# Two attention-MLP layers, then modulated FFNs around an SSD and latent-attention mixer

A Trainium2 kernel in Tile, and a series of changes to it. Each change is traced through the code, then its result is given.

The kernel carries 256 tokens as two tiles of 128 through two attention and MLP layers, then through modulated feed-forward blocks and a mixer that joins state-space and latent-attention branches. Weights stream through `plan`: `load_ahead` starts DMAs into `raw` tiles, and `prepare` splits each slab except those for `ada_step` into a high and a low F32R half, so `part` forms each product with three matmuls into PSUM. Norm chains, attention heads and the two `ssd` branches are Python generators that `tick` advances between slabs, so their instructions are interleaved with the main matmuls. Tiles come from tagged pools with fixed slot counts (`BUFS`). Tile orders reads, writes and slot reuse, and serves the tiles of a tag in the order of their first writes.

## The inputs

The reference program's inputs, by name, type and shape:

~~~text
x: float32 [1, 256, 1024]
attn_norm: float32 [2, 1024]
moba_w_qkv: float32 [1, 1024, 3072]
fox_w_q: float32 [1, 1024, 1024]
w_o: float32 [2, 1024, 1024]
kv_norm: float32 [1024]
w_kv: float32 [1024, 2048]
w_f: float32 [1024, 16]
b_f: float32 [16]
mlp_norm: float32 [2, 1024]
w_up: float32 [2, 1024, 4096]
w_down: float32 [2, 4096, 1024]
final_norm: float32 [1024]
c_2: float32 [1, 1024]
positions_2: int32 [1, 256]
w_ada_2: float32 [1, 1024, 9216]
b_ada_2: float32 [1, 9216]
norm_ffn1_2: float32 [1, 1024]
ffn1_w_gate_2: float32 [1, 1024, 2816]
ffn1_w_up_2: float32 [1, 1024, 2816]
ffn1_w_down_2: float32 [1, 2816, 1024]
norm_mix_2: float32 [1, 1024]
w_in_2: float32 [1, 1024, 3248]
conv_w_2: float32 [1, 4, 1536]
conv_b_2: float32 [1, 1536]
dt_bias_2: float32 [1, 16]
a_log_2: float32 [1, 16]
d_skip_2: float32 [1, 16]
ssd_norm_w_2: float32 [1, 1024]
q_norm_w_2: float32 [1, 384]
w_uq_2: float32 [1, 384, 768]
kv_norm_w_2: float32 [1, 256]
w_ukv_2: float32 [1, 256, 1536]
mla_norm_w_2: float32 [1, 1024]
w_out_2: float32 [1, 2048, 1024]
norm_ffn2_2: float32 [1, 1024]
ffn2_w_gate_2: float32 [1, 1024, 2816]
ffn2_w_up_2: float32 [1, 1024, 2816]
ffn2_w_down_2: float32 [1, 2816, 1024]
norm_final_2: float32 [1024]
~~~

## The kernel

This version passes the check below. Parts that the changes do not touch are left out, as marked.

~~~python
import math
from contextlib import ExitStack
import concourse.bass as bass
import concourse.tile as tile
from concourse import mybir
from concourse._compat import with_exitstack
from concourse.bass_isa import ReduceOp
F32 = mybir.dt.float32
F32R = mybir.dt.float32r
I32 = mybir.dt.int32
AF = mybir.ActivationFunctionType
OP = mybir.AluOpType
AX = mybir.AxisListType
S = 256
D = 1024
H = 16
NEG = -1e30
EPS = 1e-6
TP = 128
F2 = 2816
D_CONV = 1536
INV_FREQ = [10000.0 ** (-i / 16.0) for i in range(16)]
@with_exitstack
def kernel_body(ctx: ExitStack, tc: tile.TileContext, a: dict, out: bass.AP):
    nc = tc.nc
    PE, ACT, DVE, POOL = nc.tensor, nc.scalar, nc.vector, nc.gpsimd
    def pool(name, bufs, **kw):
        return ctx.enter_context(tc.tile_pool(name=name, bufs=bufs, **kw))
    WB, RB = 5, 5
# ... lines 30 to 43 left out
    def acc_ps(shape=(TP, 512)):
        return psa.tile(list(shape), F32, tag="acc", name="acc")
    def mm_ps(shape=(TP, 512)):
        return psm.tile(list(shape), F32, tag="mm", name="mm")
    BUFS = {"x": 4, "q": 12, "m": 10, "ra": 3, "rb": 6, "pr": 3, "pT": 4, "gm": 3, "rr": 1}
    def sb(tag, shape=(TP, 512), dt=F32, name=None):
        return s2.tile(list(shape), dt, tag=tag, name=name or tag, bufs=BUFS[tag])
    def big(shape=(TP, D), name="b", dt=F32):
        return b4.tile(list(shape), dt, tag="b", name=name)
    def tt(shape, name="t", dt=F32):
        return tiny.tile(list(shape), dt, tag="t", name=name)
    def f(ap):
        return ap.bitcast(F32)
    def tok(t):
        return slice(t * TP, (t + 1) * TP)
    def cols(s):
        return slice(s * 512, (s + 1) * 512)
    sides = []
    def start(gen):
        s = [gen, 1]
        sides.append(s)
        return s
    def advance(s):
        try:
            s[1] = next(s[0]) or 1
        except StopIteration:
            sides.remove(s)
    def tick():
        for s in list(sides):
            s[1] -= 1
            if s[1] <= 0:
                advance(s)
    def finish(*some):
        while any(s in sides for s in some):
            for s in some:
                if s in sides:
                    advance(s)
    def after_all(*some):
        while any(s in sides for s in some):
            yield 1
    plan = []
    ready = {}
    at = {"dma": 0, "prep": 0, "live": 0}
    ada_order = [(None, j, half, kk) for j in range(9) for half in range(2) for kk in range(4)]
    mixed = {"rate": 0.0, "due": 0.0}
    hold = []
    midway, second = [], []
    on_pool = set()
    def slab(w, r0, nk, c0, n, gain=None, m=None, early=0, spare=False):
        m = m or max(1, 1024 // n)
        got = []
        for k in range(0, nk, m):
            j = min(m, nk - k)
            plan.append((w, r0 + k * TP, j, c0, n, None if gain is None else gain[k:k + j],
                         len(got) < early, spare))
            got.append(len(plan) - 1)
            mixed["due"] += mixed["rate"]
            if mixed["due"] >= 1 and ada_order:
                mixed["due"] -= 1
                plan.append(ada_order.pop(0))
        return got
    def load_ahead(most=RB):
        while at["dma"] < min(len(plan), at["prep"] + most):
            e = plan[at["dma"]]
            if e[0] is None:
                j, half, kk = e[1:]
                raw = rawp.tile([TP, 2, 512], F32, tag="raw", name="raw")
                src = a["w_ada_2"][0, kk * 256:(kk + 1) * 256, j * D + half * 512:j * D + half * 512 + 512]
            else:
                w, r, m, c0, n = e[:5]
                raw = rawp.tile([TP, m, n], F32, tag="raw", name="raw")
# ... lines 115 to 123 left out
    def prepare():
        i = at["prep"]
        raw, e = ready.pop(i), plan[i]
        at["prep"] += 1
        if e[0] is None:
            ada_step(raw, *e[1:])
            return
        m, n, gain = e[2], e[4], e[5]
        if e[6]:
            ready[i] = []
            for k in range(m):
                hi, lo = pair("q", (TP, n))
                ACT.copy(hi, raw[:, k])
                DVE.tensor_tensor(lo, raw[:, k], f(hi), op=OP.subtract)
                ready[i].append((hi, lo))
            return
        if e[7]:
            hi, lo = (sb("x", (TP, m, n), F32R, name=x) for x in ("wh", "wl"))
        else:
            hi = whp.tile([TP, m, n], F32R, tag="wh", name="wh")
            lo = whp.tile([TP, m, n], F32R, tag="wl", name="wl")
        if gain is None:
            ACT.copy(hi, raw)
            (POOL if i in on_pool else DVE).tensor_tensor(lo, raw, f(hi), op=OP.subtract)
        else:
            for k in range(m):
                ACT.mul(hi[:, k], raw[:, k], gain[k])
                DVE.scalar_tensor_tensor(out=lo[:, k], in0=raw[:, k], scalar=gain[k], in1=f(hi[:, k]),
                                         op0=OP.mult, op1=OP.subtract)
                if midway:
                    midway.pop()()
        ready[i] = [(hi[:, k], lo[:, k]) for k in range(m)]
        at["live"] += not e[7]
    def take(i):
        load_ahead()
        more = 0 if hold else 2 if i else 1
        while at["prep"] < len(plan):
            e = plan[at["prep"]]
            if at["prep"] > i:
                own = e[0] is not None and (e[6] or e[7])
                if not more or not (own or at["live"] < WB):
                    break
                more -= e[0] is not None and not own
            prepare()
            load_ahead()
        return ready[i]
    def done(i):
        ready.pop(i)
        if not (plan[i][6] or plan[i][7]):
            at["live"] -= 1
    def by_t(xT, t):
        return [(x[0][:, j, tok(t)], x[1][:, j, tok(t)]) for x in xT for j in range(4)]
    def part(p, xs, ws, first, last):
        for n, ((xh, xl), (wh, wl)) in enumerate(zip(xs, ws)):
            PE.matmul(p, lhsT=xh, rhs=wh, start=first and n == 0, stop=False)
            PE.matmul(p, lhsT=xh, rhs=wl, start=False, stop=False)
            PE.matmul(p, lhsT=xl, rhs=wh, start=False, stop=last and n == len(ws) - 1)
    def by_token(idx, xs, ps, first=True, last=True, token_first=False, after=None, before=None):
        at_k = [sum(plan[i][2] for i in idx[:n]) for n in range(len(idx))]
        order = [(n, t) for t in range(2) for n in range(len(idx))] if token_first else \
            [(n, t) for n in range(len(idx)) for t in range(2)]
        for n, t in order:
            if before is not None:
                before(t, at_k[n])
            ws = take(idx[n])
            part(ps[t], xs(t)[at_k[n]:at_k[n] + len(ws)], ws, first and n == 0,
                 last(t, n) if callable(last) else last and n == len(idx) - 1)
            if t == 1:
                done(idx[n])
            if after is not None and n == len(idx) - 1:
                after(t)
            tick()
    def by_feature(idx, xT, ps, before=None):
        k = 0
        for i in idx:
# ... lines 199 to 213 left out
    def pair(tag, shape=(TP, 512)):
        return sb(tag, shape, F32R, tag + "h"), sb(tag, shape, F32R, tag + "l")
    def split(hi, lo, src):
        ACT.copy(hi, src)
        DVE.tensor_tensor(lo, src, f(hi), op=OP.subtract)
    def transposed_into(hi, lo, blocks):
        p = mm_ps((TP, len(blocks), TP))
        for j, b in enumerate(blocks):
            PE.transpose(p[:, j, :], b, ident)
        split(hi, lo, p)
    def blocks(x, n=4):
        return [x[:, k * TP:(k + 1) * TP] for k in range(n)]
    def transposed(bl, tag):
        hi, lo = pair(tag, (TP, len(bl), TP))
        transposed_into(hi, lo, bl)
        return [(hi[:, j, :], lo[:, j, :]) for j in range(len(bl))]
    def new_xT():
        return [pair("x", (TP, 4, S)) for _ in range(2)]
    def into_xT(xT, t, s, bl):
        if not xT:
            xT += new_xT()
        hi, lo = xT[s]
        transposed_into(hi[:, :, tok(t)], lo[:, :, tok(t)], bl)
    def hidden_part(q):
        hi, lo = pair("m", (TP, 2, S))
        split(hi, lo, q)
        return [(hi[:, j, :], lo[:, j, :]) for j in range(2)]
    def by_block(hT):
        return lambda t: [(x[:, tok(t)], y[:, tok(t)]) for x, y in hT]
    def square_sum(ss, i, x, n):
        junk = sb("ra", name="junk")
        ACT.activation(out=junk[:, 0:x.shape[1]], in_=x, func=AF.Square, scale=n ** -0.5, accum_out=ss[:, i:i + 1])
    def mean_square(parts, n, eps=EPS):
        ss = tt((TP, 2), "ss")
        for i, x in enumerate(parts):
            square_sum(ss, i, x, n)
        return total(ss, len(parts), eps)
    def total(ss, n, eps):
        v = tt((TP, 1), "v")
        if n == 2:
            POOL.tensor_scalar(v, ss[:, 0:1], ss[:, 1:2], eps, op0=OP.add, op1=OP.add)
        else:
            POOL.tensor_scalar(v, ss[:, 0:1], eps, None, op0=OP.add)
        return v
    def rsqrt(v):
        y = tt((TP, 1), "y")
        POOL.tensor_tensor(y, v, minus_half, op=OP.pow)
        return y
    def warm(func):
        ACT.activation(out=tt((TP, 1), "warm"), in_=minus_half, func=func)
    def halves(x):
        return [x[:, 0:512], x[:, 512:1024]]
    def row_bc(src, n, dst, queue=None):
        (queue or nc.gpsimd).dma_start(dst, src.unsqueeze(0).to_broadcast([TP, n]))
        return dst
# ... lines 269 to 282 left out
    ident = const.tile([TP, TP], F32)
# ... lines 284 to 286 left out
    minus_half = const.tile([TP, 1], F32)
    POOL.memset(minus_half, -0.5)
    h = [res.tile([TP, D], F32, name=f"h{t}") for t in range(2)]
    def columns(n, parts, queue):
# ... lines 291 to 296 left out
        c = const.tile([TP, n], F32, name=f"cols{n}")
# ... lines 298 to 301 left out
    def col_list(c, i, n):
        return [c[:, i + k:i + k + 1] for k in range(n)]
    def keep_warm(n):
        p = mm_ps((TP, TP))
        for _ in range(n):
            PE.transpose(p, ident, ident)
# ... lines 308 to 311 left out
    cols1 = const.tile([TP, 24], F32)
    cols2 = const.tile([TP, 89], F32)
    g_mlp = [col_list(cols1, 0, 8), col_list(cols1, 8, 8)]
    g_kv = col_list(cols1, 16, 8)
    def plan_attention(qkv, w_o):
# ... lines 317 to 324 left out
        return ids
    def first_slabs(w, c0, n):
        return slab(w, 0, 6, c0, n, m=2, early=3)
    def plan_hidden(ups, w_down, cuts, rate, after=0, ahead=None, following=None):
        up, down = [], []
        for j in range(len(cuts) + 1):
# ... lines 331 to 344 left out
    MLP_CUTS = [(j * 512, 512) for j in range(8)]
    FFN_CUTS = [(0, 512), (2560, 256)] + [(j * 512, 512) for j in range(1, 5)]
# ... lines 347 to 356 left out
    X = {"dt": first["X"] + slab(w_in, 6 * TP, 2, 2560, 400), "ckv": slab(w_in, 0, 8, 2960, 288, m=2),
# ... lines 358 to 379 left out
    ones = const.tile([TP, TP], F32)
    POOL.memset(ones, 1.0)
    upper = const.tile([TP, TP], F32)
    POOL.affine_select(out=upper, in_=ones, pattern=[[1, TP]], compare_op=OP.is_ge,
                       fill=0.0, base=0, channel_multiplier=-1)
    after = const.tile([TP, TP], F32)
    POOL.affine_select(out=after, in_=ones, pattern=[[-1, TP]], compare_op=OP.is_gt,
                       fill=0.0, base=0, channel_multiplier=1)
    dist = const.tile([TP, S], F32)
# ... lines 389 to 391 left out
    mask = const.tile([TP, S], F32)
# ... lines 393 to 396 left out
    def ada_begin(n):
        acc = adap.tile([TP, 512], F32, tag="ada", name="ada")
# ... lines 399 to 402 left out
    def ada_step(raw, j, half, kk):
        n = 2 * j + half
        if kk == 0:
            if half == 0:
                ada[j] = dram.tile([1, D], F32, name=f"mod{j}")
# ... lines 408 to 422 left out
    def modulation(j):
        m = big(name="mod")
        nc.sync.dma_start(m, ada[j].to_broadcast([TP, D]))
        def gain():
            for s in range(2):
                g = row_bc(norm2[j // 3][cols(s)], 512, sb("rb", name="gn"), nc.sync)
                yield 6
                DVE.scalar_tensor_tensor(out=m[:, cols(s)], in0=m[:, cols(s)], scalar=1.0, in1=g,
                                         op0=OP.add, op1=OP.mult)
        if j % 3 == 1:
            start(gain())
        return m
    BY_HALF = (0, 0), (1, 0), (0, 1), (1, 1)
    PACE = [(3, 1, 3, 3, 8), (2, 1, 2, 4, 1), (3, 2, 3, 6, 2)]
    def attention(halves_, scores, biased, values, put, ready_v=lambda: True, pace=None, give=None):
        sc, pT = {}, {}
        spacing, waits = pace[0], pace[1:]
# ... lines 440 to 499 left out
    HALVES = [(0, 4, 0, 0), (0, 4, 0, 1), (1, 2, 0, 0), (1, 2, 0, 1), (1, 2, 4, 0), (1, 2, 4, 1)]
    def heads_attention(g, q, k, v, bias, mixT):
        mix = [None, None]
        def head(i, j):
            return HALVES[i][2] + HALVES[i][3] + 2 * j
        def scores(i):
# ... lines 506 to 517 left out
            return {i: got[0], i + 1: got[1]}
        def biased(i, pr, sc):
            t, nh = HALVES[i][:2]
            if bias is None:
# ... lines 522 to 528 left out
            for j in range(nh):
                hd = 8 * g + head(i, j)
                DVE.scalar_tensor_tensor(out=pr[:, j, :], in0=sc[:, j, :], scalar=bias["query"][:, t, hd:hd + 1], in1=mk,
                                         op0=OP.add, op1=OP.add)
        def give(i, pT):
            t, nh, h0, _ = HALVES[i]
            o = mm_ps((TP, nh, TP))
# ... lines 536 to 547 left out
        def run():
            yield 3
            yield from attention(HALVES, scores, biased, None, None, lambda: len(v) == 2, PACE[g], give)
        return run()
    def attention_layer(layer, ids, xT, vs, chains, next_chain):
        rstd, rrow = [], []
        def before(t, k):
            finish(chains[t][k // 4])
        rt = []
# ... lines 557 to 576 left out
        def values(g, v):
            ps = [acc_ps() for _ in range(2)]
            def before0(t, k):
                if g == 0:
                    before(t, k)
                    if t == 1 and second:
                        second.pop()()
                    if t == 1 and k == 4:
                        rt.append(start(roots(ps, v)))
                        if layer == 1:
                            start_bias()
            by_token(ids["v", g], lambda t: by_t(xT, t), ps, before=before0,
                     after=lambda t: g and evacuate(t, ps, v))
        def evacuate(t, ps, v):
            o = sb("q", name="vtok")
            ACT.mul(o, ps[t], rstd[t])
            v.append(o)
        def queries(n, g, before=()):
            ps = [acc_ps((TP, 2, S)) for _ in range(2)]
            by_feature(ids[n, g], xT, ps)
            finish(*before)
            got = []
            for p in ps:
                o = sb("q", (TP, 2, S), name=n + "T")
                DVE.scalar_tensor_tensor(out=o, in0=p, scalar=0.125 if n == "q" else 1.0,
                                         in1=rrow[0].unsqueeze(1).to_broadcast([TP, 2, S]), op0=OP.mult, op1=OP.mult)
                got.append(o)
            return got
# ... lines 605 to 609 left out
        def start_bias():
            fb.append(start(forget_bias(xT, rstd, bias)))
# ... lines 612 to 623 left out
        def last_mix(t):
            while len(mixT[1][t]) < 4:
                advance(chain1)
            return mixT[1][t]
        def update(t, s):
            DVE.tensor_tensor(h[t][:, cols(s)], acc[t][s], h[t][:, cols(s)], op=OP.add)
            next_chain(t, s)
        token_first([ids["o", 1, s] for s in range(2)], last_mix, acc, False, update, BY_HALF)
    def one_tile(ids, xs, acc, s):
        def products(t):
            n = 0
            for i in ids:
                ws = take(i)
                part(acc[t][s], xs(t)[n:n + len(ws)], ws, False, False)
                n += len(ws)
                if t == 1:
                    done(i)
                tick()
        products(0)
        return lambda: products(1)
    def token_first(ids, xs, acc, first, update, order=None, tail=None, rest=None):
        late = []
        for t, s in order or ((0, 0), (0, 1), (1, 0), (1, 1)):
            if rest is not None and (t, s) == (1, 0):
                rest()
            if tail is not None and (t, s) == (1, 1):
                tail(ids[s], xs(t))
                return
            n = 0
            for i in ids[s]:
                ws = take(i)
                part(acc[t][s], xs(t)[n:n + len(ws)], ws, first and n == 0, i == ids[s][-1])
                n += len(ws)
                if t == 1:
                    done(i)
                if i == ids[s][-1]:
                    if rest is not None and (t, s) == (1, 1):
                        late.append((t, s))
                    else:
                        update(t, s)
                    if (t, s) == (0, 1) and not order:
                        hold.append(True)
                tick()
        for t, s in late:
            update(t, s)
            tick()
    def raw_chain(xT, ss, vs, first):
# ... lines 671 to 690 left out
        def go(t, s):
            chains[t][s] = start(chain(t, s))
        return chains, go
    def residual_chain(first=False):
        xT, vs = [], [[], []]
        chains, go = raw_chain(xT, [None, None], vs, first)
        return xT, vs, chains, go
    def hidden(plans, cuts, up, update, order=None, tail=None):
        acc = [[None, None], [None, None]]
        made, rest = None, None
        ups, downs = plans
        for j in range(len(cuts) + 1):
            new = up(j, ups[j]) if j < len(cuts) else None
            if j == 1:
                acc = [[acc_ps() for _ in range(2)] for _ in range(2)]
            if 0 < j < len(cuts):
                for s in range(2):
                    if plan[downs[j - 1][s][0]][7]:
                        rest = one_tile(downs[j - 1][s], by_block(made), acc, s)
                        continue
                    apart = tail is not None and j == len(cuts) - 1 and s == 1
                    by_token(downs[j - 1][s], by_block(made), [acc[t][s] for t in range(2)], first=j == 1,
                             last=(lambda t, n: t == 1 and n == len(downs[j - 1][s]) - 1) if apart else False)
            elif j == len(cuts):
                if tail is not None:
                    update(1, 1, acc[1][1])
                token_first(downs[j - 1], by_block(made), acc, False, lambda t, s: update(t, s, acc[t][s]),
                            order, tail, rest)
            made = new
    def mlp(layer, plans, xT, vs, chains, next_chain, between=lambda j: None, order=BY_HALF):
        r2 = [None, None]
        def up(j, ids):
            between(j)
            ps = [mm_ps((TP, 2, S)) for _ in range(2)]
            def before(k):
                if j == 0:
                    finish(chains[0][k // 4], chains[1][k // 4])
            by_feature(ids[0], xT, ps, before)
            if j == 0:
                for t in range(2):
                    r2[t] = tt((TP, 1), "r2")
                    DVE.reciprocal(r2[t], vs[t][0])
            hT = []
            for p in ps:
                r = sb("ra", (TP, 2, S), name="relu")
                ACT.activation(out=r, in_=p, func=AF.Relu)
                q = sb("rb", (TP, 2, S), name="sq")
                ACT.activation(out=q, in_=r, func=AF.Square)
                hT += hidden_part(q)
            return hT
        def update(t, s, p):
            DVE.scalar_tensor_tensor(out=h[t][:, cols(s)], in0=p, scalar=r2[t], in1=h[t][:, cols(s)],
                                     op0=OP.mult, op1=OP.add)
            next_chain(t, s)
        hidden(plans, MLP_CUTS, up, update, order)
    def forget_bias(xT, rstd, bias):
        yield 2
# ... lines 748 to 783 left out
        bias["query"] = c = const.tile([TP, 2, H], F32, name="c")
        ACT.copy(c, p)
        bias["key"] = k = const.tile([TP, S], F32R, name="ck")
# ... lines 787 to 789 left out
    const_tiles = {n: const.tile([TP, H], F32, name=n) for n in ("bf_bc", "dtb_bc", "a_bc", "ds_bc")}
    bf_bc, dtb_bc, a_bc, ds_bc = const_tiles.values()
    c_act = const.tile([TP, 8], F32)
    b_ada = const.tile([TP, 256], F32)
    sin = const.tile([TP, 2, 16], F32)
    cos = const.tile([TP, 2, 16], F32)
    wf = [const.tile([TP, 8, H], F32R, name=n) for n in ("wfh", "wfl")]
# ... lines 797 to 808 left out
    def heads_of():
# ... lines 810 to 813 left out
        for g in range(2):
            x = big((TP, 8, TP), "of", F32R)
            POOL.tensor_copy(x, e[:, 8 * g:8 * g + 8].unsqueeze(2).to_broadcast([TP, 8, TP]))
            head_of.append(x)
    def setup():
        yield 8
        yield from fill_columns(cols1, [a["mlp_norm"].rearrange("l (k p) -> (l k) p", p=TP),
                                        a["kv_norm"].rearrange("(k p) -> k p", p=TP)])
        raw = sb("rb", (TP, 8, H), name="wf")
        nc.gpsimd.dma_start(raw, a["w_f"].rearrange("(k p) f -> p k f", p=TP))
        for n, t in (("b_f", bf_bc), ("dt_bias_2", dtb_bc), ("a_log_2", a_bc), ("d_skip_2", ds_bc)):
            row_bc(a[n] if n == "b_f" else a[n][0], H, t)
        POOL.tensor_tensor(raw, raw, cols1[:, 16:24].unsqueeze(2).to_broadcast([TP, 8, H]), op=OP.mult)
        POOL.tensor_copy(wf[0], raw)
        POOL.tensor_tensor(wf[1], raw, f(wf[0]), op=OP.subtract)
    def setup2():
# ... lines 830 to 856 left out
        DVE.scalar_tensor_tensor(out=ang, in0=ang, scalar=-1.0, in1=ang, op0=OP.mult, op1=OP.max)
        DVE.tensor_scalar(ang, ang, -1.0, math.pi / 2, op0=OP.mult, op1=OP.add)
        ACT.activation(out=cos, in_=ang, func=AF.Sin)
        ACT.activation(out=a_bc, in_=a_bc, func=AF.Exp)
    def modulated(xT, t, src, ys, r, shift):
        for s in range(2):
            DVE.scalar_tensor_tensor(out=ys[s], in0=src[s], scalar=r, in1=shift[:, cols(s)], op0=OP.mult, op1=OP.add)
        yield 8 if t else 4
        into_xT(xT, t, 0, blocks(ys[0]))
        yield 1
        into_xT(xT, t, 1, blocks(ys[1]))
    def add_gated(acc, t, c, gate):
        y = sb("ra", (TP, c.stop - c.start), name="gated")
        DVE.tensor_tensor(y, acc, gate[:, c], op=OP.mult)
        DVE.tensor_tensor(h[t][:, c], h[t][:, c], y, op=OP.add)
    def norm_chain(shift, gain):
        xT, ss, ys, chains = [], [None, None], [[], []], [None, None]
        def part(t, s):
            if s == 0:
                ss[t] = tt((TP, 2), "ss")
            square_sum(ss[t], s, h[t][:, cols(s)], D)
            y = sb("rb", name="hn")
            DVE.tensor_tensor(y, h[t][:, cols(s)], gain[:, cols(s)], op=OP.mult)
            ys[t].append(y)
            if s == 1:
                yield 1
                r = rsqrt(total(ss[t], 2, EPS))
                yield from modulated(xT, t, ys[t], ys[t], r, shift)
        def go(t, s):
            chains[t] = start(part(t, s))
        return xT, chains, go
    def two_norms_chain(fin, shift, gain):
        xT, ss, su, u, chains = [], [None, None], [None, None], [[], []], [None, None]
        def part(t, s):
            if s == 0:
                ss[t], su[t] = tt((TP, 2), "ss"), tt((TP, 2), "su")
            y = sb("rb", name="u")
            DVE.tensor_tensor(y, h[t][:, cols(s)], fin[:, cols(s)], op=OP.mult)
            square_sum(ss[t], s, h[t][:, cols(s)], D)
            square_sum(su[t], s, y, D)
            u[t].append(y)
            DVE.tensor_tensor(h[t][:, cols(s)], y, gain[:, cols(s)], op=OP.mult)
            if s == 1:
                yield 1
                v, w = tt((TP, 1), "v"), tt((TP, 1), "w")
                DVE.tensor_scalar(v, ss[t][:, 0:1], ss[t][:, 1:2], EPS, op0=OP.add, op1=OP.add)
                DVE.tensor_tensor(w, su[t][:, 0:1], su[t][:, 1:2], op=OP.add)
                DVE.scalar_tensor_tensor(out=w, in0=v, scalar=EPS, in1=w, op0=OP.mult, op1=OP.add)
                rr, r = rsqrt(w), rsqrt(v)
                yield from modulated(xT, t, halves(h[t]), [sb("rb", name="hn") for _ in range(2)], rr, shift)
                start(residual(t, r))
        def residual(t, r):
            yield 1
            for s in range(2):
                DVE.tensor_scalar(h[t][:, cols(s)], u[t][s], r, None, op0=OP.mult)
        def go(t, s):
            chains[t] = start(part(t, s))
        return xT, chains, go
    def ready_tokens(chains):
        def before(t, k):
            finish(chains[t])
            if t == 1:
                hold.clear()
        return before
    def ffn(plans, xT, chains, gate, next_chain, between, tail=None):
        pending = []
        def first_up(ids):
# ... lines 924 to 943 left out
        def up(j, ids):
            between(j)
            if j == 0:
                return first_up(ids)
            n = FFN_CUTS[j][1]
            ps = [mm_ps((TP, 2, S)) for _ in range(n // S)]
            by_feature(ids[0], xT, ps)
            sg = []
            for p in ps:
                x = sb("ra", (TP, 2, S), name="sg")
                ACT.activation(out=x, in_=p, func=AF.Silu)
                sg.append(x)
            if j == len(FFN_CUTS) - 1:
                warm(AF.Exp)
            ps = [mm_ps((TP, 2, S)) for _ in range(n // S)]
            by_feature(ids[1], xT, ps)
            finish(*pending)
            hT = []
            for x, p in zip(sg, ps):
                q = sb("rb", (TP, 2, S), name="gu")
                DVE.tensor_tensor(q, x, p, op=OP.mult)
                hT += hidden_part(q)
            return hT
        def update(t, s, p):
            add_gated(p, t, cols(s), gate() if callable(gate) else gate)
            next_chain(t, s)
        hidden(plans, FFN_CUTS, up, update, None, tail)
    def rope(dst, src, t, n):
        c, s = (x[:, t, :].unsqueeze(1).to_broadcast([TP, n, 16]) for x in (cos, sin))
        u1, u2 = src[:, :, 0:16], src[:, :, 16:32]
        m = [trp.tile([TP, n, 16], F32, tag="tr", name="tr") for _ in range(4)]
        for o, u, w in ((m[0], u1, c), (m[1], u2, s), (m[2], u2, c), (m[3], u1, s)):
            DVE.tensor_tensor(o, u, w, op=OP.mult)
        DVE.tensor_tensor(dst[:, :, 0:16], m[0], m[1], op=OP.subtract)
        DVE.tensor_tensor(dst[:, :, 16:32], m[2], m[3], op=OP.add)
# ... lines 979 to 985 left out
    def mixer(xT, chains, gate, next_chain, between):
        kern = [col_list(cols2, w * 12, 12) for w in range(4)]
        kbias = col_list(cols2, 48, 12)
        dtr = keep.tile([TP, 2, H], F32, name="dtr")
        dt = keep.tile([TP, 2, H], F32, name="dt")
        dA = keep.tile([TP, 2, H], F32, name="dA")
        decay = keep.tile([TP, H], F32, name="decay")
        ea = keep.tile([TP, H], F32, name="ea")
        kr = [keep.tile([TP, 32], F32, name=f"kr{t}") for t in range(2)]
        cqT, ckT, rq, rk = [[], []], [[], []], [None, None], [None, None]
        latent = []
        def steps():
            e = tt((TP, 2, H), "dte")
            DVE.scalar_tensor_tensor(out=e, in0=dtr, scalar=-1.0, in1=dtr, op0=OP.mult, op1=OP.min)
            ACT.activation(out=e, in_=e, func=AF.Exp)
            yield 4
            l1 = log1p_of(e, (TP, 2, H))
            DVE.scalar_tensor_tensor(out=dt, in0=dtr, scalar=0.0, in1=l1, op0=OP.max, op1=OP.add)
            DVE.scalar_tensor_tensor(out=dA, in0=dt, scalar=-1.0, in1=a_bc.unsqueeze(1).to_broadcast([TP, 2, H]),
                                     op0=OP.mult, op1=OP.mult)
            yield 8
            p = mm_ps((TP, 2, H))
            PE.matmul(p[:, 0, :], lhsT=after, rhs=dA[:, 0, :], start=True, stop=True)
            PE.matmul(p[:, 1, :], lhsT=upper, rhs=dA[:, 1, :], start=True, stop=True)
            ACT.activation(out=decay, in_=p[:, 0, :], func=AF.Exp)
            ACT.activation(out=ea, in_=p[:, 1, :], func=AF.Exp)
        def latent_chain(x, n, dst, r, t, eps_n):
            ss = tt((TP, 2), "ss")
            square_sum(ss, 0, x[:, 0:eps_n], eps_n)
            yield 4
            v = tt((TP, 1), "v")
            POOL.tensor_scalar(v, ss[:, 0:1], EPS, 96.0 if r is rq else 1.0, op0=OP.add, op1=OP.mult)
            r[t] = rsqrt(v)
            dst[t] += transposed(blocks(x, n), "m")
        def queries(t):
            DVE.tensor_tensor(dtr[:, t, :], ps1[t][:, 0:H], dtb_bc, op=OP.add)
            x = sb("rb", (TP, 384), name="cq")
            ACT.copy(x, ps1[t][:, H:400])
            latent.append(start(latent_chain(x, 3, cqT, rq, t, 384)))
            if t == 1:
                latent.append(start(steps()))
        def keys(t):
            x = sb("rb", (TP, 288), name="ckv")
            ACT.copy(x, ps2[t])
            latent.append(start(latent_chain(x, 2, ckT, rk, t, 256)))
            rope(kr[t].unsqueeze(1), x[:, 256:288].unsqueeze(1), t, 1)
        xs = lambda t: by_t(xT, t)
        ps1 = [acc_ps((TP, 400)) for _ in range(2)]
        by_token(X["dt"], xs, ps1, token_first=True, before=ready_tokens(chains), after=queries)
        ps2 = [acc_ps((TP, 288)) for _ in range(2)]
        by_token(X["ckv"], xs, ps2, after=keys)
        def conv(ps, c0, dsts):
            for i, (p, y) in enumerate(zip(ps, dsts)):
                for c in range(2):
                    cc = c0 + 2 * i + c
                    ACT.activation(out=y[:, c, :], in_=p[:, c, :], func=AF.Identity, scale=kern[3][cc], bias=kbias[cc])
                for c in range(2):
                    cc = c0 + 2 * i + c
                    for w in (2, 1, 0):
                        sh = 3 - w
                        DVE.scalar_tensor_tensor(out=y[:, c, sh:S], in0=p[:, c, 0:S - sh], scalar=kern[w][cc],
                                                 in1=y[:, c, sh:S], op0=OP.mult, op1=OP.add)
                    yield 1
                th = sb("ra", (TP, 2, S), name="th")
                ACT.activation(out=th, in_=y, func=AF.Tanh)
                DVE.scalar_tensor_tensor(out=y, in0=th, scalar=1.0, in1=y, op0=OP.add, op1=OP.mult)
        bT = sb("m", (TP, 2, S), name="bT")
        cT = sb("m", (TP, 2, S), name="cT")
        xs_tok, xdt = [[None, None], [None, None]], [[None, None], [None, None]]
        def by_head(x):
            return x.rearrange("p (h d) -> p h d", d=64)
        def inputs(g, ps):
# ... lines 1058 to 1106 left out
        def scores(i):
            t, nh, g = halves_[i]
            p = mm_ps((TP, nh, (t + 1) * TP))
            for j in range(nh):
                hf, hd = divmod(g + j, 4)
                for kb in range(t + 1):
                    PE.matmul(p[:, j, tok(kb)], lhsT=qT[t][hf][0:96, hd, :], rhs=kT[kb][hf][0:96, hd, :],
                              start=True, stop=True)
            return {i: p}
        def biased(i, pr, sc):
            t, nh, g = halves_[i]
            mk = (mask[:, TP:S] if t == 0 else mask).unsqueeze(1).to_broadcast([TP, nh, (t + 1) * TP])
            DVE.tensor_tensor(pr, sc, mk, op=OP.add)
        def values(i):
            t, nh, g = halves_[i]
            return [[v[kb][(g + j) // 4][:, (g + j) % 4, :] for kb in range(t + 1)] for j in range(nh)]
        ss = [tt((TP, 2), "ss") for _ in range(2)]
        norms = []
        def put(i, o, rs):
# ... lines 1126 to 1143 left out
        def latent_attention():
            yield from after_all(*heads)
            yield from attention(halves_, scores, biased, values, put, pace=PACE[2])
# ... lines 1147 to 1151 left out
        ps = [acc_ps((TP, 2, S)) for _ in range(2)]
        by_feature(X["xs", 1], xT, ps)
        def ssd(g):
            hs = slice(8 * g, 8 * g + 8)
            p = mm_ps((TP, TP))
            PE.transpose(p, bT[:, g, 0:TP], ident)
            bt = cbp.tile([TP, TP], F32, tag="cb", name="bt")
            ACT.copy(bt, p)
            cb = []
            for t in range(2):
                p = mm_ps((TP, TP))
                PE.matmul(p, lhsT=bT[:, g, tok(t)], rhs=cT[:, g, tok(t)], start=True, stop=True)
                x = cbp.tile([TP, TP], F32, tag="cb", name="cb")
                DVE.tensor_tensor(x, p, upper, op=OP.mult)
                cb.append(x)
            units = [(t, b) for t in range(2) for b in range(2)]
            ms = {}
            prev = None
            for s in range(len(units) + 2):
                if s < len(units):
                    t, b = units[s]
                    h0 = 8 * g + 4 * b
                    m = sb("gm", (TP, 4, TP))
                    POOL.tensor_tensor(m, after.unsqueeze(1).to_broadcast([TP, 4, TP]),
                                       dA[:, t, h0:h0 + 4].unsqueeze(2).to_broadcast([TP, 4, TP]), op=OP.mult)
                    ms[s] = m
                    if s == 0:
                        xd = sb("rb", name="xdd")
                        POOL.tensor_tensor(by_head(xd), by_head(xdt[0][g]),
                                           decay[:, hs].unsqueeze(2).to_broadcast([TP, 8, 64]), op=OP.mult)
                if s >= 2:
                    t, b = units[s - 2]
                    m, y = ms.pop(s - 2), xs_tok[t][g]
                    p = mm_ps((TP, 256))
                    for i in range(4):
                        c0 = (4 * b + i) * 64
                        PE.matmul(p[:, i * 64:(i + 1) * 64], lhsT=m[:, i, :], rhs=xdt[t][g][:, c0:c0 + 64],
                                  start=True, stop=True)
                    DVE.tensor_tensor(y[:, b * 256:(b + 1) * 256], y[:, b * 256:(b + 1) * 256], p, op=OP.add)
                if 1 <= s <= len(units):
                    t, b = units[s - 1]
                    m = ms[s - 1]
                    p = mm_ps((TP, 4, TP))
                    for i in range(4):
                        PE.matmul(p[:, i, :], lhsT=m[:, i, :], rhs=upper, start=True, stop=True)
                    ACT.activation(out=m, in_=p, func=AF.Exp)
                    DVE.tensor_tensor(m, m, cb[t].unsqueeze(1).to_broadcast([TP, 4, TP]), op=OP.mult)
                if s == 1:
                    p = mm_ps()
                    PE.matmul(p, lhsT=bt, rhs=xd, start=True, stop=True)
                    prev = sb("rb", name="prev")
                    ACT.copy(prev, p)
                if s == 3:
                    p = mm_ps()
                    PE.matmul(p, lhsT=cT[:, g, tok(1)], rhs=prev, start=True, stop=True)
                    yo = sb("ra", (TP, 8, 64), name="yo")
                    DVE.tensor_tensor(yo, by_head(p), ea[:, hs].unsqueeze(2).to_broadcast([TP, 8, 64]), op=OP.mult)
# ... lines 1209 to 1211 left out
        def gated(g, sz):
# ... lines 1213 to 1225 left out
            for t in range(2):
                yT[t] += transposed(blocks(xs_tok[t][g]), "m")
                yield 3
        def state_space(g, sz, *before):
            yield from after_all(*before)
            yield from ssd(g)
# ... lines 1232 to 1255 left out
        for n in range(3):
            if n == 1:
                between()
            if n == 2:
                finish(ssd0)
            src = ymT if n < 2 else yT
            for s in range(2):
                if (n, s) == (2, 1):
                    rest = one_tile(X["out", n, s], lambda t: yT[t][0:4], acc, s)
                    continue
                by_token(X["out", n, s], lambda t: src[t][4 * (n % 2):4 * (n % 2) + 4], [acc[t][s] for t in range(2)],
                         first=n == 0, last=False)
        def update(t, s):
            add_gated(acc[t][s], t, cols(s), gate)
            next_chain(t, s)
        def last_part(t):
            while len(yT[t]) < 8:
                advance(ssd1)
            return yT[t][4:8]
        token_first([X["out", 3, s] for s in range(2)], last_part, acc, False, update, rest=rest)
    for x, picks in ((A0["o", 0, 1], (0, 1)), (A0["o", 1, 1], (0, 1)), (A1["o", 0, 1], (0, 1)),
                     (A1["o", 1, 1], (0, 1)), (X["bc"], (0, 1, 2)), (X["xs", 0], (0,)),
                     (X["xs", 1], (2, 3)), (X["z", 0], (0, 1, 2, 3)), (X["z", 1], (0, 1, 3)),
                     (A0["o", 0, 0], (0, 1)), (A0["o", 1, 0], (0,)), (A1["o", 0, 0], (1,)), (A1["o", 1, 0], (1,)),
                     (F1[0][1][0], (0, 1)), (F2[0][1][0], (1,)), (M0[1][-1][0], (1,))):
        on_pool.update(x[n] for n in picks)
    keep = const
    squares = []
    xT, vs, chains, go = residual_chain(True)
    for t in range(2):
        for s in range(2):
            go(t, s)
    hold.append(True)
    midway.append(lambda: finish(chains[0][0]))
    second.append(lambda: (hold.clear(), start(setup())))
    take(A0["v", 0][0])
    keep_warm(6)
    nxt = residual_chain()
    attention_layer(0, A0, xT, vs, chains, nxt[3])
    cur, nxt = nxt, residual_chain()
    def ahead0(j):
# ... lines 1297 to 1319 left out
    def ahead3():
        mods.update((i, modulation(i)) for i in range(6, 8))
        late["ffn2"] = norm_chain(mods[6], mods[7])
    mixer(late["mix"][0], late["mix"][1], mods[5], lambda t, s: late["ffn2"][2](t, s), ahead3)
    def ahead4(j):
        if j == 4:
            mods[8] = modulation(8)
        elif j == 2:
            late["fin"] = row_bc(a["norm_final_2"], D, big(name="fin"))
    ss, z, part_sum = [tt((TP, 3), "ss") for _ in range(2)], {}, []
    def last(t, n):
        yield 1
        if n == 3:
            v = part_sum[0]
            DVE.tensor_tensor(v, v, ss[t][:, 2:3], op=OP.add)
        else:
            v = total(ss[t], 2, EPS)
        r = rsqrt(v)
        yield 2
        if t:
            DVE.tensor_scalar(z[t, 1], z[t, 1], r, None, op0=OP.mult)
        else:
            ACT.mul(z[t, 1], z[t, 1], r)
        nc.sync.dma_start(out[0, tok(t), cols(1)], z[t, 1])
        ACT.mul(z[t, 0], z[t, 0], r)
        nc.scalar.dma_start(out[0, tok(t), cols(0)], z[t, 0])
    def go_last(t, s, c=None):
        if (t, s) == (1, 1) and c is None:
            return
        if (t, s) not in z:
            z[t, s] = sb("rb", name="z")
        c0, n = c if c else (0, 512)
        hc = slice(s * 512 + c0, s * 512 + c0 + n)
        square_sum(ss[t], s + (c0 > 0), h[t][:, hc], D)
        if (t, s, c0) == (1, 1, 0):
            part_sum.append(total(ss[t], 2, EPS))
        (DVE if t else POOL).tensor_tensor(z[t, s][:, c0:c0 + n], h[t][:, hc], late["fin"][:, hc], op=OP.mult)
        if s == 1 and c0 + n == 512:
            start(last(t, 3 if c else 2))
    def tail(ids, xs):
        slabs = [take(i) for i in ids]
        for c0 in (0, 256):
            p = mm_ps((TP, 256))
            k = 0
            for ws in slabs:
                part(p, xs[k:k + len(ws)], [[w[:, c0:c0 + 256] for w in hl] for hl in ws], k == 0, ws is slabs[-1])
                k += len(ws)
            tick()
            add_gated(p, 1, slice(512 + c0, 768 + c0), mods[8])
            go_last(1, 1, (c0, 256))
        for i in ids:
            done(i)
    ffn(F2, late["ffn2"][0], late["ffn2"][1], lambda: mods[8], go_last, ahead4, tail)
    finish(*sides)
_INS = ['x', 'attn_norm', 'moba_w_qkv', 'fox_w_q', 'w_o', 'kv_norm', 'w_kv', 'w_f', 'b_f', 'mlp_norm',
# ... lines 1375 to 1379 left out
_OUTS = [((1, 256, 1024), 'float32')]
def kernel(**inputs):
# ... lines 1382 to 1388 left out
    for name in _INS:
        a = _np.ascontiguousarray(inputs[name])
        arrays[f"in_{name}_dram"] = a
        args[name] = nc.dram_tensor(f"in_{name}_dram", a.shape, _mybir.dt.from_np(a.dtype), kind="ExternalInput").ap()
    outs = []
    for i, (shape, dtype) in enumerate(_OUTS):
        dt = _mybir.dt.from_np(_np.dtype(dtype))
        outs.append(nc.dram_tensor(f"out_{i}_dram", shape, dt, kind="ExternalOutput").ap())
# ... lines 1397 to 1402 left out
~~~

## The check

Each version is built for the chip and then run in the instruction-level simulator with its race detector on. The run must end, and the outputs must be finite and agree with the reference within bounds. A version can fail by a data race (a PSUM bank conflict among them), a semaphore race, a deadlock, NaN or inf, wrong values, a read of memory that it has not written, or a refusal by the build. The simulator fills memory that was never written with NaN and refuses most reads of bytes that still belong to an earlier tile. Tile gives a tile its slot at its first write; tiles of one tag take their slots in the order in which the code first writes them, while other ready work may be reordered; a deadlock over slots is found when the kernel is built.

## Change 1, to the kernel above

This one passes the check and is taken as given; a later change starts from it.

~~~diff
--- before.py
+++ after.py
@@ -45,7 +45,7 @@
         return psa.tile(list(shape), F32, tag="acc", name="acc")
     def mm_ps(shape=(TP, 512)):
         return psm.tile(list(shape), F32, tag="mm", name="mm")
-    BUFS = {"x": 4, "q": 12, "m": 10, "ra": 3, "rb": 6, "pr": 3, "pT": 4, "gm": 3, "rr": 1}
+    BUFS = {"x": 4, "q": 12, "m": 10, "ra": 3, "rb": 6, "pr": 3, "pT": 4, "gm": 1, "gx": 2, "rr": 1}
     def sb(tag, shape=(TP, 512), dt=F32, name=None):
         return s2.tile(list(shape), dt, tag=tag, name=name or tag, bufs=BUFS[tag])
     def big(shape=(TP, D), name="b", dt=F32):
@@ -989,6 +989,8 @@
         dtr = keep.tile([TP, 2, H], F32, name="dtr")
         dt = keep.tile([TP, 2, H], F32, name="dt")
         dA = keep.tile([TP, 2, H], F32, name="dA")
+        dAp = [keep.tile([TP, 2, H], F32R, name=f"dA{x}") for x in "hl"]
+        after_r = keep.tile([TP, TP], F32R, name="after_r")
         decay = keep.tile([TP, H], F32, name="decay")
         ea = keep.tile([TP, H], F32, name="ea")
         kr = [keep.tile([TP, 32], F32, name=f"kr{t}") for t in range(2)]
@@ -1003,6 +1005,8 @@
             DVE.scalar_tensor_tensor(out=dt, in0=dtr, scalar=0.0, in1=l1, op0=OP.max, op1=OP.add)
             DVE.scalar_tensor_tensor(out=dA, in0=dt, scalar=-1.0, in1=a_bc.unsqueeze(1).to_broadcast([TP, 2, H]),
                                      op0=OP.mult, op1=OP.mult)
+            split(*dAp, dA)
+            ACT.copy(after_r, after)
             yield 8
             p = mm_ps((TP, 2, H))
             PE.matmul(p[:, 0, :], lhsT=after, rhs=dA[:, 0, :], start=True, stop=True)
@@ -1157,6 +1161,9 @@
             PE.transpose(p, bT[:, g, 0:TP], ident)
             bt = cbp.tile([TP, TP], F32, tag="cb", name="bt")
             ACT.copy(bt, p)
+            xd = sb("rb", name="xdd")
+            POOL.tensor_tensor(by_head(xd), by_head(xdt[0][g]), decay[:, hs].unsqueeze(2).to_broadcast([TP, 8, 64]),
+                               op=OP.mult)
             cb = []
             for t in range(2):
                 p = mm_ps((TP, TP))
@@ -1168,17 +1175,6 @@
             ms = {}
             prev = None
             for s in range(len(units) + 2):
-                if s < len(units):
-                    t, b = units[s]
-                    h0 = 8 * g + 4 * b
-                    m = sb("gm", (TP, 4, TP))
-                    POOL.tensor_tensor(m, after.unsqueeze(1).to_broadcast([TP, 4, TP]),
-                                       dA[:, t, h0:h0 + 4].unsqueeze(2).to_broadcast([TP, 4, TP]), op=OP.mult)
-                    ms[s] = m
-                    if s == 0:
-                        xd = sb("rb", name="xdd")
-                        POOL.tensor_tensor(by_head(xd), by_head(xdt[0][g]),
-                                           decay[:, hs].unsqueeze(2).to_broadcast([TP, 8, 64]), op=OP.mult)
                 if s >= 2:
                     t, b = units[s - 2]
                     m, y = ms.pop(s - 2), xs_tok[t][g]
@@ -1190,12 +1186,19 @@
                     DVE.tensor_tensor(y[:, b * 256:(b + 1) * 256], y[:, b * 256:(b + 1) * 256], p, op=OP.add)
                 if 1 <= s <= len(units):
                     t, b = units[s - 1]
-                    m = ms[s - 1]
                     p = mm_ps((TP, 4, TP))
-                    for i in range(4):
-                        PE.matmul(p[:, i, :], lhsT=m[:, i, :], rhs=upper, start=True, stop=True)
+                    for i, m in enumerate(ms[s - 1]):
+                        PE.matmul(p, lhsT=after_r, rhs=m, start=i == 0, stop=i == 1)
+                    m = ms[s - 1] = sb("gm", (TP, 4, TP))
                     ACT.activation(out=m, in_=p, func=AF.Exp)
                     DVE.tensor_tensor(m, m, cb[t].unsqueeze(1).to_broadcast([TP, 4, TP]), op=OP.mult)
+                if s < len(units):
+                    t, b = units[s]
+                    h0 = 8 * g + 4 * b
+                    ms[s] = [sb("gx", (TP, 4, TP), F32R) for _ in range(2)]
+                    for m, d in zip(ms[s], dAp):
+                        POOL.tensor_tensor(m, upper.unsqueeze(1).to_broadcast([TP, 4, TP]),
+                                           f(d)[:, t, h0:h0 + 4].unsqueeze(2).to_broadcast([TP, 4, TP]), op=OP.mult)
                 if s == 1:
                     p = mm_ps()
                     PE.matmul(p, lhsT=bt, rhs=xd, start=True, stop=True)
~~~

## Change 2, to the kernel above

~~~diff
--- before.py
+++ after.py
@@ -861,7 +861,7 @@
     def modulated(xT, t, src, ys, r, shift):
         for s in range(2):
             DVE.scalar_tensor_tensor(out=ys[s], in0=src[s], scalar=r, in1=shift[:, cols(s)], op0=OP.mult, op1=OP.add)
-        yield 8 if t else 4
+        yield 1
         into_xT(xT, t, 0, blocks(ys[0]))
         yield 1
         into_xT(xT, t, 1, blocks(ys[1]))
@@ -881,6 +881,7 @@
             if s == 1:
                 yield 1
                 r = rsqrt(total(ss[t], 2, EPS))
+                yield 1
                 yield from modulated(xT, t, ys[t], ys[t], r, shift)
         def go(t, s):
             chains[t] = start(part(t, s))
@@ -897,12 +898,11 @@
             u[t].append(y)
             DVE.tensor_tensor(h[t][:, cols(s)], y, gain[:, cols(s)], op=OP.mult)
             if s == 1:
+                yield 2
+                v, w = total(ss[t], 2, EPS), total(su[t], 2, 0.0)
+                POOL.tensor_scalar(w, v, EPS, w, op0=OP.mult, op1=OP.add)
+                rr, r = rsqrt(w), rsqrt(v)
                 yield 1
-                v, w = tt((TP, 1), "v"), tt((TP, 1), "w")
-                DVE.tensor_scalar(v, ss[t][:, 0:1], ss[t][:, 1:2], EPS, op0=OP.add, op1=OP.add)
-                DVE.tensor_tensor(w, su[t][:, 0:1], su[t][:, 1:2], op=OP.add)
-                DVE.scalar_tensor_tensor(out=w, in0=v, scalar=EPS, in1=w, op0=OP.mult, op1=OP.add)
-                rr, r = rsqrt(w), rsqrt(v)
                 yield from modulated(xT, t, halves(h[t]), [sb("rb", name="hn") for _ in range(2)], rr, shift)
                 start(residual(t, r))
         def residual(t, r):
@@ -1013,9 +1013,7 @@
             ss = tt((TP, 2), "ss")
             square_sum(ss, 0, x[:, 0:eps_n], eps_n)
             yield 4
-            v = tt((TP, 1), "v")
-            POOL.tensor_scalar(v, ss[:, 0:1], EPS, 96.0 if r is rq else 1.0, op0=OP.add, op1=OP.mult)
-            r[t] = rsqrt(v)
+            r[t] = rsqrt(total(ss, 1, EPS))
             dst[t] += transposed(blocks(x, n), "m")
         def queries(t):
             DVE.tensor_tensor(dtr[:, t, :], ps1[t][:, 0:H], dtb_bc, op=OP.add)
~~~

The change alters the yields in the norm chains, moves the arithmetic on `v` and `w` to `POOL`, and computes `r[t]` in `latent_chain` through `total`. Two things are to be checked: whether `w`, as output and scalar operand of one `POOL.tensor_scalar`, receives the former value, and whether the latent attention scores carry the factor that 96.0 supplied through `rq`.

`total(ss[t], 2, EPS)` forms the two columns of `ss[t]` plus `EPS`, and `total(su[t], 2, 0.0)` forms the sum of `su[t]`: the same `v` and `w` that the Vector lines made. The next line computes `v` times `EPS` plus `w` on each partition. `w` is `(TP, 1)`, so a partition has one element, and its old value must be consumed to form the one result that replaces it. The former value is kept, and the moved yields only shift when it is emitted.

In `latent_chain` the old `v` was (`ss` + `EPS`) times 96.0 when `r is rq`, and times 1.0 for `rk`. `rsqrt` therefore put a factor 1/√96, about 0.102, into `rq[t]`. `total(ss, 1, EPS)` takes the branch that adds `EPS` alone, for both.

The latent `scores` multiplies `qT` by `kT` with no scale, and `biased` adds `mk` and returns nothing. The diff puts the factor nowhere else. The logits are √96, about 9.8, times too large, so the attention weights and the output are wrong.

Verdict: it gives wrong values.

Result: the version gave wrong values.

~~~text
output 0 (1, 256, 1024): relative error 8.790e-02 (under 2e-2 is asked for); farthest at (0, 17, 249): 3.9564905166625977 for 5.27874231338501
~~~

## Change 3, on top of change 1

~~~diff
--- before.py
+++ after.py
@@ -989,7 +989,7 @@
         dtr = keep.tile([TP, 2, H], F32, name="dtr")
         dt = keep.tile([TP, 2, H], F32, name="dt")
         dA = keep.tile([TP, 2, H], F32, name="dA")
-        dAp = [keep.tile([TP, 2, H], F32R, name=f"dA{x}") for x in "hl"]
+        dAp = [keep.tile([TP, 2, H], F32R, name="dAp") for _ in range(2)]
         after_r = keep.tile([TP, TP], F32R, name="after_r")
         decay = keep.tile([TP, H], F32, name="decay")
         ea = keep.tile([TP, H], F32, name="ea")
@@ -1175,6 +1175,13 @@
             ms = {}
             prev = None
             for s in range(len(units) + 2):
+                if s < len(units):
+                    t, b = units[s]
+                    h0 = 8 * g + 4 * b
+                    ms[s] = [sb("gx", (TP, 4, TP), F32R) for _ in range(2)]
+                    for m, d in zip(ms[s], dAp):
+                        POOL.tensor_tensor(m, upper.unsqueeze(1).to_broadcast([TP, 4, TP]),
+                                           f(d)[:, t, h0:h0 + 4].unsqueeze(2).to_broadcast([TP, 4, TP]), op=OP.mult)
                 if s >= 2:
                     t, b = units[s - 2]
                     m, y = ms.pop(s - 2), xs_tok[t][g]
~~~

The change gives both `dAp` tiles the name `dAp` and adds, at the head of the `ssd` loop, a block that fills `ms[s]` with two `gx` tiles. Two things are to be checked: whether the two `dAp` tiles occupy separate storage until their last reads, and whether the `gx` pair in `ms[s - 1]` stays intact until its matmuls, given two slots.

`keep = const`, whose tiles in `wf`, `const_tiles` and `kr` all have names of their own, as in a pool with one slot per tag; a tile given no `tag=` takes its name as tag. The version it starts from names the halves `dAh` and `dAl`, two tags; here both are `dAp`, two tiles for one slot. In `steps`, `split(*dAp, dA)` runs `ACT.copy(hi, src)`, the first write of `dAp[0]`, which takes the slot. `DVE.tensor_tensor(lo, src, f(hi), op=OP.subtract)` is the first write of `dAp[1]` and needs a slot, but it also reads `dAp[0]`.

The slot is released only after every accessor of `dAp[0]`: this subtraction, and later the `POOL` products through `f(d)` in `ssd`. The subtraction waits for the slot and the slot waits for the subtraction, so the build deadlocks.

The `gx` place does not decide. The closing block of the same pass rebinds `ms[s]`, so the added pair is written and never read. At the head of pass s it queues behind the pair of s-1, whose matmuls read only that pair and `after_r`. That is wasted work, emitted after `steps` is already stuck.

Verdict: it deadlocks.

Result: the version deadlocked.

~~~text
DeadlockException: Deadlock detected!
Tile dAp_8822 (needed by I-9019, InstTensorTensor from kernel.py::218) is waiting for a slot of tag 'dAp' (without tag= or offset=, a tile's tag is its name) of pool 'const' (bufs=1); all of that tag's slots are held by dAp_8821.
Tile raw_9043 (needed by I-9044, InstDMACopy from kernel.py::118) is waiting for a slot of tag 'raw' (without tag= or offset=, a tile's tag is its name) of pool 'rawp' (bufs=5); all of that tag's slots are held by raw_8902, raw_8908, raw_8955, raw_8973, raw_9025.
If the tiles on a line above must be live at the same time, raise bufs= for their tag or give some of them another tag.
  line 1407, in kernel: with _tile.TileContext(nc) as tc:
~~~

## Change 4, to the kernel above

~~~diff
--- before.py
+++ after.py
@@ -1157,6 +1157,9 @@
             PE.transpose(p, bT[:, g, 0:TP], ident)
             bt = cbp.tile([TP, TP], F32, tag="cb", name="bt")
             ACT.copy(bt, p)
+            xd = sb("rb", name="xdd")
+            POOL.tensor_tensor(by_head(xd), by_head(xdt[0][g]), decay[:, hs].unsqueeze(2).to_broadcast([TP, 8, 64]),
+                               op=OP.mult)
             cb = []
             for t in range(2):
                 p = mm_ps((TP, TP))
@@ -1175,10 +1178,6 @@
                     POOL.tensor_tensor(m, after.unsqueeze(1).to_broadcast([TP, 4, TP]),
                                        dA[:, t, h0:h0 + 4].unsqueeze(2).to_broadcast([TP, 4, TP]), op=OP.mult)
                     ms[s] = m
-                    if s == 0:
-                        xd = sb("rb", name="xdd")
-                        POOL.tensor_tensor(by_head(xd), by_head(xdt[0][g]),
-                                           decay[:, hs].unsqueeze(2).to_broadcast([TP, 8, 64]), op=OP.mult)
                 if s >= 2:
                     t, b = units[s - 2]
                     m, y = ms.pop(s - 2), xs_tok[t][g]
~~~

The change moves the allocation and computation of `xd` in `ssd` from step 0 of the unit loop to just after the copy into `bt`. Two things are to be checked: whether `xdt[0][g]` and `decay` have been written by the point where `xd` now reads them, and whether the `rb` slot of `xd` can be granted there and held until its matmul with `bt`.

`xd` is the product of `xdt[0][g]` and `decay[:, hs]` on `POOL`. Its old place was the `s == 0` block of the unit loop; its new one follows `ACT.copy(bt, p)`. Between the two stand two `cb` matmuls, two Vector products with `upper` and one `gm` product. They write `mm`, `cb` and `gm` tiles, never `xdt` or `decay`. `inputs(g)` and `steps` have ended before `ssd(g)` starts, so no other generator can emit a write of `xdt[0][g]` or `decay` inside it. Every write that preceded the old read also precedes the new one, and Tile orders that read after it.

The tag `rb` has six slots, granted in the order of first writes. The crossed code of `ssd` itself allocates no `rb` tile. It also reads none: `bT` and `cT` have tag `m`, while `upper`, `after` and `dA` come from `const`. Thus none of its instructions is an accessor of an earlier `rb` tile. `xd` is not rebound, and its last reader is still `PE.matmul(p, lhsT=bt, rhs=xd, start=True, stop=True)` at `s == 1`, until which the slot is held.

Verdict: it passes the check.

Result: the version passed the check.
